# A change to a kernel

A Trainium2 kernel in Tile. Each change is traced through the code before it is run; then its result is given, and at the end why.

## The inputs

From the reference program:

~~~python
D_MODEL = 1024
BATCH = 1
SEQ = 512
DEPTH = 2
N_EVEN = (DEPTH + 1) // 2
N_ODD = DEPTH // 2
HEAD_DIM = 64
ATT_HEADS = D_MODEL // (2 * HEAD_DIM)
ATT_WIDTH = ATT_HEADS * HEAD_DIM
ROPE_DIM = HEAD_DIM // 4
ROPE_THETA = 500000.0
DILATED_BRANCHES = ((128, 1), (512, 4), (2048, 16))
ATT_BLOCK = 128
NEG_INF = -1e30
SSM_WIDTH = D_MODEL - ATT_WIDTH
SSM_GROUP = 16
SSM_GROUPS = SSM_WIDTH // SSM_GROUP
SSM_STATE = 64
EVEN_IN = 3 * ATT_WIDTH + SSM_WIDTH
LRU_WIDTH = D_MODEL
LRU_BLOCKS = 4
LRU_BLOCK_DIM = LRU_WIDTH // LRU_BLOCKS
CONV_WIDTH = 4
RG_C = 8.0
FFN_HIDDEN = -(-8 * D_MODEL // (3 * 256)) * 256
NORM_EPS = 1e-6
kernel_name = 'hybrid_dilated_attn_s5_rglru_block'
~~~

The reference program's inputs, by name, type and shape:

~~~text
x: float32 [1, 512, 1024]
positions: int32 [1, 512]
norm_mix_pre: float32 [2, 1024]
norm_mix_post: float32 [2, 1024]
norm_ffn_pre: float32 [2, 1024]
norm_ffn_post: float32 [2, 1024]
ev_w_in: float32 [1, 1024, 2048]
ev_w_out: float32 [1, 1024, 1024]
s5_a_re: float32 [1, 32, 64]
s5_a_im: float32 [1, 32, 64]
s5_log_dt: float32 [1, 32]
s5_b_re: float32 [1, 32, 64, 16]
s5_b_im: float32 [1, 32, 64, 16]
s5_c_re: float32 [1, 32, 16, 64]
s5_c_im: float32 [1, 32, 16, 64]
s5_d: float32 [1, 32, 16]
s5_w_glu: float32 [1, 512, 512]
od_w_in: float32 [1, 1024, 2048]
od_w_out: float32 [1, 1024, 1024]
rg_conv_w: float32 [1, 4, 1024]
rg_conv_b: float32 [1, 1024]
rg_w_r: float32 [1, 4, 256, 256]
rg_b_r: float32 [1, 1024]
rg_w_i: float32 [1, 4, 256, 256]
rg_b_i: float32 [1, 1024]
rg_lam: float32 [1, 1024]
ffn_w_gate: float32 [2, 1024, 2816]
ffn_w_up: float32 [2, 1024, 2816]
ffn_w_down: float32 [2, 2816, 1024]
~~~

## The kernel

This version passes the check below. Parts that the changes do not touch are left out, as marked.

~~~python
import heapq
import math
from contextlib import ExitStack
import numpy as np
import concourse.bass as bass
import concourse.tile as tile
from concourse import mybir
from concourse._compat import with_exitstack
F32 = mybir.dt.float32
F32R = mybir.dt.float32r
I32 = mybir.dt.int32
AF = mybir.ActivationFunctionType
ALU = mybir.AluOpType
PSUM = bass.MemoryType.PSUM
DRAM = bass.MemoryType.DRAM
P = 128
# ... lines 17 to 19 left out
NT = S // P
# ... lines 21 to 26 left out
SG = 32
SP = 64
CH = 16
TC = 8
# ... lines 31 to 64 left out
    c[:, C_BIAS:C_BIAS + 512] = np.where(n > 0, -np.log(np.maximum(n, 1)), 1e30)
    c[:, C_PERM:C_PERM + P] = np.roll(np.eye(P, dtype=np.float32), SP, axis=1)
    c[:, C_JR:C_JR + 9] = np.arange(9)
    half = np.arange(RH, dtype=np.float64)
    c[:, C_FREQ:C_FREQ + RH] = 500000.0 ** (-(half * 2.0 / 16.0))
    for q in range(4):
        c[32 * q:32 * q + 32:2, C_EYE16:C_EYE16 + CH] = np.eye(CH)
    return c
@with_exitstack
def hybrid_trunk(
    ctx: ExitStack,
    tc: tile.TileContext,
    x, positions, norm_mix_pre, norm_mix_post, norm_ffn_pre, norm_ffn_post,
    ev_w_in, ev_w_out, s5_a_re, s5_a_im, s5_log_dt, s5_b_re, s5_b_im, s5_c_re, s5_c_im,
    s5_d, s5_w_glu, od_w_in, od_w_out, rg_conv_w, rg_conv_b, rg_w_r, rg_b_r, rg_w_i, rg_b_i,
    rg_lam, ffn_w_gate, ffn_w_up, ffn_w_down,
    consts, out, dbg=None,
):
    nc = tc.nc
    dve, act, pool = nc.vector, nc.scalar, nc.gpsimd
    sb = ctx.enter_context(tc.tile_pool(name="sb", bufs=1))
    psum = ctx.enter_context(tc.tile_pool(name="psum", bufs=1, space=PSUM))
    dr = ctx.enter_context(tc.tile_pool(name="dr", bufs=1, space=DRAM))
# ... lines 88 to 97 stand in the diff
    def start(gen, delay=0.0):
        heapq.heappush(steps, (clock[0] + delay, seq[0], gen))
        seq[0] += 1
    def step_one():
        due, _, gen = heapq.heappop(steps)
        clock[0] = max(clock[0], due)
        try:
            start(gen, next(gen))
        except StopIteration:
            pass
    def tick():
        while steps and steps[0][0] <= clock[0]:
            step_one()
    def drain():
        while steps:
            step_one()
    in_order = [False]
    ready = set()
    def seq_of(ins):
        if in_order[0]:
            tc.keep_in_program_order(ins)
    class Products:
        def matmul(self, o, lhsT, rhs, start, stop):
# ... lines 121 to 133 left out
    def place(nm, dtype, base=None):
# ... lines 135 to 141 left out
    class Raw:
        def __init__(self, nk, n, nm, src=None, base=None):
            self.n, self.step = n, S // n
            self.parts, self.places = [], []
            for i in range(0, nk, self.step):
                t, p = place(f"wraw_{nm}_{i}", F32, base)
                self.parts.append(shaped(t, n))
                self.places.append(p)
# ... lines 150 to 153 left out
    class Chunk:
        def __init__(self, raw, nm, alloc=None, view=None, base=None):
            n, self.step = raw.n, raw.step
            self.places, self.parts = [], []
            for i, src in enumerate(raw.parts):
                pair = []
                for q in ("hi", "lo"):
                    if alloc is not None:
                        t = alloc(f"w{q}_{nm}_{i}")
                    else:
                        t, p = place(f"w{q}_{nm}_{i}", F32R, base)
                        self.places.append(p)
                    pair.append(shaped(t, n))
                self.parts.append(pair)
# ... lines 168 to 182 left out
    def wchunk(src, nk, n, nm, **kw):
        return Chunk(Raw(nk, n, nm, src), nm, **kw)
    def wcols(w, c0, nk, nm, **kw):
        return wchunk(w[:, c0:c0 + P].rearrange("(k p) n -> p k n", p=P), nk, P, nm, **kw)
    def wrows(w, k0, nk, c0, nm, **kw):
        return wchunk(w[k0 * P:(k0 + nk) * P, c0:c0 + 512].rearrange("(k p) n -> p k n", p=P), nk, 512, nm, **kw)
    def wrows_cg(w, k0, nk, c0, nm, **kw):
# ... lines 190 to 193 left out
        return Chunk(raw, nm, **kw)
# ... lines 195 to 206 left out
    xtok = [fp.tile([P, D], F32, name=f"xtok{t}") for t in range(NT)]
# ... lines 208 to 213 left out
        for nm, ap in lst:
# ... lines 215 to 244 left out
    posi = sb.tile([NT, P], I32, name="posi")
    nc.sync.dma_start(posi, positions.rearrange("o (t p) -> (o t) p", p=P))
    ident = cst[:, C_ID:C_ID + P]
    perm = cst[:, C_PERM:C_PERM + P]
    ones = sb.tile([P, P], F32, name="ones")
    dve.memset(ones, 1.0)
    neghalf = sb.tile([P, NT], F32, name="neghalf")
    dve.memset(neghalf, -0.5)
    halfpi = sb.tile([P, 1], F32, name="halfpi")
    dve.memset(halfpi, math.pi / 2)
    sgn = sb.tile([P, 1], F32, name="sgn")
    dve.memset(sgn[0:SP], 1.0)
    dve.memset(sgn[SP:P], -1.0)
    cols = sb.tile([P, P], F32, name="cols")
    def turn_vecs(i):
        b = side(f"vps{i}")
        pe.transpose(b[:, 0:SP], vecs[i], ident[0:SP, 0:SP])
        dve.tensor_copy(cols[:, i * SP:(i + 1) * SP], b[:, 0:SP])
    def col(nm, i):
        r = vcol[nm] + i
        return cols[:, r:r + 1]
    turn_vecs(0)
    def rstd_of(ssum, n, nm, mark=lambda ins: None):
        t = sb.tile([P, n], F32, tag="rs_t", bufs=2, name=f"rst_{nm}")
        y = sb.tile([P, n], F32, tag="rs_y", bufs=2, name=f"rsy_{nm}")
        mark(dve.tensor_scalar(t, ssum, 1.0 / D, EPS, op0=ALU.mult, op1=ALU.add))
        mark(pool.tensor_tensor(y, t, neghalf[:, 0:n], op=ALU.pow))
        return y
    def col_sums(srcs, t0, n, nm):
        b = side(f"cs_{nm}")
        for t in range(n):
            ss = srcs(t0 + t)
            for i, s in enumerate(ss):
                pe.matmul(b[:, t:t + 1], lhsT=s, rhs=ones[:, 0:1], start=(i == 0), stop=(i == len(ss) - 1))
        return b[:, 0:n]
    def bcast_row(r, n, nm):
        b = side(f"bc_{nm}")
        for t in range(n):
            pe.matmul(b[:, t * P:(t + 1) * P], lhsT=r[:, t:t + 1].to_broadcast([P, P]), rhs=ident, start=True, stop=True)
        return b[:, 0:n * P]
    def bcast_sb(r, nm):
        b = bcast_row(r, NT, nm)
        o = sb.tile([P, S], F32, tag="bcast", bufs=1, name=f"bcs_{nm}")
        act.activation(o, b, AF.Copy)
        return o
    xT = [sb.tile([P, S], F32, tag="xT", bufs=NF, name=f"xT_{f}") for f in range(NF)]
    def xg_tiles(nm):
        return ([sb.tile([P, S], F32R, tag="xh", bufs=NF, name=f"xh_{nm}{f}") for f in range(NF)],
                [sb.tile([P, S], F32R, tag="xl", bufs=NF, name=f"xl_{nm}{f}") for f in range(NF)])
    def pre_rstd(nm):
        accs = []
        for f in (0, 4, 1, 5, 2, 6, 3, 7):
            eng = dve if f < NF // 2 else pool
            if f % (NF // 2) == 0:
                accs.append(sb.tile([P, S], F32, tag="sqacc", bufs=2, name=f"sqacc_{nm}{f}"))
                act.activation(accs[-1], xT[f], AF.Square)
            else:
                q = sb.tile([P, S], F32, tag="sq", bufs=2, name=f"sq_{nm}{f}")
                act.activation(q, xT[f], AF.Square)
                acc = accs[f // (NF // 2)]
                eng.tensor_tensor(acc, acc, q, op=ALU.add)
        return rstd_of(col_sums(lambda t: [a[:, t * P:(t + 1) * P] for a in accs], 0, NT, nm), NT, nm)
    def out_proj(wget, ks, yh, yl, pname, layer, nm, otile, gname, glayer, ntail, tail_alloc, early):
        n = len(ks)
        o = []
        acc = sb.tile([P, S], F32, tag="sqacc", bufs=2, name=f"oacc_{nm}")
        banks = [bank(f"op_{nm}0{i}") for i in range(4)]
        for i0 in range(0, n, 2):
            w2 = wget(ks[i0], 0, f"{nm}0_{i0}")
            for kk in range(2):
                k = ks[i0 + kk]
                for i in range(4):
                    mm3(banks[i], [a[:, i * P:(i + 1) * P] for a in w2(kk)],
                        yh[k], yl[k], i0 + kk == 0, i0 + kk == n - 1)
            w2.free()
        for i in range(4):
            t = otile(i, f"o_{nm}{i}")
            dve.tensor_copy(t, banks[i])
            if i == 0:
                act.activation(acc, banks[i], AF.Square)
            else:
                q = sb.tile([P, S], F32, tag="sq", bufs=2, name=f"osq_{nm}{i}")
                act.activation(q, banks[i], AF.Square)
                pool.tensor_tensor(acc, acc, q, op=ALU.add)
            o.append(t)
        banks = [bank(f"op_{nm}1{i}") for i in range(4)]
        for i0 in range(0, n - ntail, 2):
            w2 = wget(ks[i0], 512, f"{nm}1_{i0}")
            for kk in range(2):
                k = ks[i0 + kk]
                for i in range(4):
                    mm3(banks[i], [a[:, i * P:(i + 1) * P] for a in w2(kk)],
# ... lines 337 to 339 left out
        for i in range(4):
            t = otile(4 + i, f"o_{nm}{4 + i}")
            act.activation(t, banks[i], AF.Copy)
            o.append(t)
# ... lines 344 to 347 left out
        def norm_half(h):
            def srcs(t):
                return [acc[:, t * P:(t + 1) * P], acc2[h][:, t % 2 * P:(t % 2 + 1) * P]]
            yield NORM_CS[h]
            cs = col_sums(srcs, 2 * h, 2, f"{nm}{h}")
            r = rstd_of(cs, 2, f"{nm}{h}", seq_of)
            yield NORM_BC[h]
            row = bcast_row(r, 2, f"{nm}{h}")
            late = []
            def split_lo():
                f = late.pop(0)
                seq_of(dve.scalar_tensor_tensor(xl[f][:, HS[h]], xT[f][:, HS[h]], col(gname, glayer * NF + f),
                                                xh[f][:, HS[h]].bitcast(F32), op0=ALU.mult, op1=ALU.subtract))
            for f in range(NF):
# ... lines 362 to 370 left out
                late.append(f)
# ... lines 372 to 377 left out
        for h in range(2):
            for i in range(4):
                b = bank(f"op_{nm}2{h}{i}")[:, 0:HT]
# ... lines 381 to 392 left out
        for w2 in tw:
            w2.free()
        bs = half_cols(0, first, xh, xl, None, nm)
        drain()
        in_order[0] = False
        return xh, xl, (first, bs)
    def rows_of(w):
        return lambda k, c0, nm, **kw: wrows(w, k, 2, c0, nm, **kw)
# ... lines 401 to 403 left out
    NFIRST = 4
    def first_cols(lst, nm):
        return [wcols(w, c0, NF, f"{nm}{i}", base=sb) for i, (w, c0) in enumerate(lst[:NFIRST])]
    def half_cols(h, ws, xh, xl, bs, nm):
        if bs is None:
            bs = [bank(f"{nm}b{i}") for i in range(NFIRST)]
# ... lines 410 to 420 left out
    def gemm_cols(lst, first, xh, xl, nm, evac):
        ws, bs = first
        half_cols(1, ws, xh, xl, bs, nm)
        for w2 in ws:
            w2.free()
        yield
        for i in range(NFIRST):
            evac(i, bs[i])
        for i in range(NFIRST, len(lst)):
            w2 = wcols(lst[i][0], lst[i][1], NF, f"{nm}{i}")
            b = bank(f"{nm}b{i}")
            for k in range(NF):
                mm3(b, w2(k), xh[k], xl[k], k == 0, k == NF - 1)
            w2.free()
            evac(i, b)
    def run(gen, mid):
        next(gen)
        mid()
        for _ in gen:
            pass
    def ffn_cols(layer):
        return [(w[layer], n * P) for n in range(NH) for w in (ffn_w_gate, ffn_w_up)]
    def ffn_up(layer, xh, xl, first, nm, hp):
        cols2 = ffn_cols(layer)
        hidden = []
        env = {}
        HK = NF // 2
        def mid():
            env["rb"] = bcast_sb(pre_rstd(nm), nm)
        def gated(gt, ut, n):
            dve.tensor_tensor(gt, gt, env["rb"], op=ALU.mult)
            act.activation(gt, gt, AF.Silu)
            pool.tensor_tensor(ut, ut, env["rb"], op=ALU.mult)
            h = hp.tile([P, S], F32, tag=f"hh{n}", name=f"hh_{nm}{n}")
            pool.tensor_tensor(h, ut, gt, op=ALU.mult)
            hidden.append(h)
        def out_tiles(n):
            return (sb.tile([P, S], F32, tag="gt", bufs=2, name=f"gt_{nm}{n}"),
                    sb.tile([P, S], F32, tag="ut", bufs=2, name=f"ut_{nm}{n}"))
        def evac(i, b):
            n = i // 2
            if i % 2 == 0:
                env[n] = out_tiles(n)
                dve.tensor_copy(env[n][0], b)
            else:
                act.activation(env[n][1], b, AF.Copy)
        heads = gemm_cols(cols2[:NFIRST], first, xh, xl, nm, evac)
        next(heads)
        def pair_weights(n, alloc=None, base=None):
            r0, r1 = [Raw(NF, P, f"{nm}{n}{i}", cols2[2 * n + i][0][:, n * P:(n + 1) * P].rearrange(
                "(k p) n -> p k n", p=P), base=base) for i in range(2)]
            (a11, a12), (a21, a22) = r0.parts, r1.parts
            rs = Raw(NF, P, f"s_{nm}{n}", base=base)
            rt = Raw(HK, P, f"t_{nm}{n}")
            (s1, s4), (s2,) = rs.parts, rt.parts
# ... lines 476 to 481 left out
        for q in range(NFIRST // 2 + 3):
            retired.add((hp, f"hh{q}"))
        wa, wc, wd, wb = pair_weights(
            NFIRST // 2, lambda name: hp.tile([P, S], F32R, tag=f"hh{next(own)}", name=name), sb)
        t1 = [(xh[k][:, HS[1]], xl[k][:, HS[1]]) for k in range(HK)]
        th, tl = [], []
        for k in range(HK):
            a = hp.tile([P, S], F32, tag=f"hh{7 + k % 2}", name=f"xa_{nm}{k}")
            b = hp.tile([P, S], F32, tag=f"hh{9 + k % 2}", name=f"xb_{nm}{k}")
# ... lines 491 to 493 left out
            (t2, t3), (t4, t0) = [(t[:, 0], t[:, 1]) for t in raw.parts]
            dve.tensor_tensor(t0, a[:, HS[1]], a[:, HS[0]], op=ALU.subtract)
            dve.tensor_tensor(t3, b[:, HS[1]], a[:, HS[1]], op=ALU.subtract)
            dve.tensor_tensor(t2, b[:, HS[1]], t0, op=ALU.subtract)
            dve.tensor_tensor(t4, t2, b[:, HS[0]], op=ALU.subtract)
            h = hp.tile([P, 3, HT], F32R, tag="tq", bufs=8, name=f"th_{nm}{k}")
            l = hp.tile([P, 3, HT], F32R, tag="tq", bufs=8, name=f"tl_{nm}{k}")
            for src, hi, lo in ((raw.parts[0], h[:, 0:2], l[:, 0:2]), (t4, h[:, 2], l[:, 2]), (t0, *t1[k])):
# ... lines 502 to 504 left out
            th.append(h)
            tl.append(l)
        for _ in heads:
            pass
        give([(hp, f"hh{q}") for q in range(7, NH)])
# ... lines 510 to 520 left out
        for n in range(NFIRST // 2, NH):
            if n > NFIRST // 2:
                for q in range(n + 3):
                    retired.add((hp, f"hh{q}"))
                places[:] = [p for p in places if p not in retired]
                wa, wc, wd, wb = pair_weights(n)
            b0, b1, b2 = [bank(f"{nm}{i}b{n}") for i in range(3)]
            b3 = side(f"{nm}3b{n}")
# ... lines 529 to 537 left out
            if n == NFIRST // 2:
                mid()
                for i in range(n):
                    gated(*env[i], i)
# ... lines 542 to 551 left out
            dve.tensor_tensor(ut[:, HS[1]], u3, b2[:, HS[0]], op=ALU.add)
            dve.tensor_tensor(gt[:, HS[1]], u4, b2[:, HS[1]], op=ALU.add)
            gated(gt, ut, n)
        hh, hl = [], []
        for n in range(NH):
            if n < 4:
                h, _ = place(f"hi_{nm}{n}", F32R, hp)
            elif n < 16:
                h = sb.tile([P, S], F32R, tag="xh" if n < 12 else "xl", bufs=NF, name=f"hi_{nm}{n}")
            else:
                h = hp.tile([P, 3, HT], F32R, tag="tq", bufs=8, name=f"hi_{nm}{n}")
                h = h.rearrange("p a n -> p (a n)")[:, 0:S]
            act.activation(h, hidden[n], AF.Copy)
            if n == 0:
                l = place(f"lo_{nm}{n}", F32R, hp)[0]
            else:
                l = hp.tile([P, S], F32R, tag=f"hh{n - 1}", name=f"lo_{nm}{n}")
            dve.tensor_tensor(l, hidden[n], h.bitcast(F32), op=ALU.subtract)
            hh.append(h)
            hl.append(l)
        return hh, hl
    def spare(i, name):
        return sb.tile([P, S], F32, tag="gt" if i < 2 else "ut", bufs=2, name=name)
    def ffn(layer, xh, xl, first):
        with tc.tile_pool(name=f"hid{layer}", bufs=1) as hp:
            places[:0] = [(hp, f"w{i}") for i in range(EXTRA)]
            hh, hl = ffn_up(layer, xh, xl, first, f"f{layer}", hp)
            def otile(i, name):
                if i < 4:
                    return spare(i, name)
                return hp.tile([P, S], F32, tag=f"hh{i - 1}", name=name)
            free = iter([21, 0, 1, 2, *range(7, 15)])
            def alloc(name):
                return hp.tile([P, S], F32R, tag=f"hh{next(free)}", name=name)
            got = out_proj(rows_of(ffn_w_down[layer]), list(range(NH)), hh, hl, "p1", layer, f"fd{layer}", otile,
                           "g0", layer + 1, 6, alloc, lambda: first_cols(odd_cols(), "xb"))
            places[:] = [p for p in places if p[0] is sb]
        return got
    def ffn_last(xh, xl, first):
        hp = ctx.enter_context(tc.tile_pool(name="hid1", bufs=1))
        places[:0] = [(hp, f"w{i}") for i in range(EXTRA)]
        hh, hl = ffn_up(1, xh, xl, first, "f1", hp)
        xk = [None] * (2 * NT)
        for h in range(2):
            bs = [bank(f"xkps{t}{h}") for t in range(NT)]
            for t in range(NT):
                for i in range(4):
                    pe.transpose(bs[t][:, i * P:(i + 1) * P], xT[h * 4 + i][:, t * P:(t + 1) * P], ident)
            for t in range(NT):
                act.activation(xT[h * 4 + t], bs[t], AF.Copy)
                xk[2 * t + h] = xT[h * 4 + t]
        grow = [place(f"grow{h}", F32)[0] for h in range(2)]
        for h in range(2):
            nc.sync.dma_start(grow[h], norm_ffn_post[1:2, h * 512:(h + 1) * 512].partition_broadcast(P))
        banks = [[bank(f"fo{t}{h}") if 2 * t + h < 6 else side(f"fo{t}{h}") for h in range(2)] for t in range(NT)]
        def mm(t, h, k, w2):
            hi, lo = w2(h)
            tt = slice(t * P, t * P + P)
            o = banks[t][h]
            pe.matmul(o, lhsT=hh[k][:, tt], rhs=hi, start=(k == 0), stop=False)
            pe.matmul(o, lhsT=hh[k][:, tt], rhs=lo, start=False, stop=False)
            pe.matmul(o, lhsT=hl[k][:, tt], rhs=hi, start=False, stop=(k == NH - 1))
        def wdown(k):
            return wchunk(ffn_w_down[1][k * P:(k + 1) * P, :].rearrange("p (h n) -> p h n", n=S), 2, S, f"fo{k}")
        ntail = 4
        for k in range(NH - ntail):
            w2 = wdown(k)
            for t in range(NT):
                for h in range(2):
                    mm(t, h, k, w2)
            w2.free()
        tw = [wdown(k) for k in range(NH - ntail, NH)]
        for t in range(NT):
            ss = sb.tile([P, 2], F32, tag="ss", bufs=2, name=f"ss{t}")
            ys = []
            for h in range(2):
                for j in range(ntail):
                    mm(t, h, NH - ntail + j, tw[j])
                q = sb.tile([P, S], F32, tag="sq", bufs=2, name=f"fsq{t}{h}")
                act.activation(q, banks[t][h], AF.Square, accum_out=ss[:, h:h + 1])
                y = sb.tile([P, S], F32, tag="gt" if h else "ut", bufs=2, name=f"yo{t}{h}")
                dve.tensor_tensor(y, banks[t][h], grow[h], op=ALU.mult)
                ys.append(y)
            s1 = sb.tile([P, 1], F32, tag="s1", bufs=2, name=f"s1{t}")
            dve.tensor_tensor(s1, ss[:, 0:1], ss[:, 1:2], op=ALU.add)
            r = rstd_of(s1, 1, f"fin{t}")
# ... lines 638 to 640 left out
    def wrap(pl, a, n, nm, eng=None):
# ... lines 642 to 654 left out
    def sincos(pl, a, n, nm, sscale=1.0):
# ... lines 656 to 678 left out
    def s5_turn(lp):
        rows, drow = s5_raw["rows"], s5_raw["drow"]
        b = side("s5pps")
# ... lines 682 to 702 left out
        for i in range(2):
            b = side(f"s5cps{i}")
# ... lines 705 to 709 left out
    def s5_params(lp, T):
        with tc.tile_pool(name="s5t", bufs=1) as tp:
# ... lines 712 to 799 left out
            m1 = lp.tile([P, SG, TC], F32, name="s5m1")
            m2 = lp.tile([P, SG, TC], F32, name="s5m2")
            act.activation(m1[H0], mr[H0], AF.Copy)
            act.activation(m1[H1], mi[H1], AF.Copy)
            act.activation(m2[H0], mi[H0], AF.Copy, scale=-1.0)
            act.activation(m2[H1], mr[H1], AF.Copy)
            T.update(a1=a1, a2=a2, m1=m1, m2=m2)
        return T
    W4 = GP * NK
    def s5_tables(lp, T, pc):
        gs = slice(pc * GP, pc * GP + GP)
        gm = lp.tile([P, GP, 9, CH], F32, tag="s5gm", bufs=2, name=f"s5gm{pc}")
        tm = lp.tile([P, GP, 9, CH], F32, tag="s5tm", name=f"s5tm{pc}")
# ... lines 813 to 816 left out
        em = lp.tile([P, GP, CH, TC], F32, tag="s5em", bufs=2, name=f"s5em{pc}")
        tn = lp.tile([P, GP, CH, TC], F32, tag="s5tn", name=f"s5tn{pc}")
# ... lines 819 to 822 left out
        pool.tensor_tensor(em, bb(0), mb("m1"), op=ALU.mult)
# ... lines 824 to 828 left out
        cs = lp.tile([P, GP, 8, 8], F32, tag="s5cs", bufs=2, name=f"s5cs{pc}")
        sn = lp.tile([P, GP, 8, 8], F32, tag="s5sn", bufs=2, name=f"s5sn{pc}")
        t2 = lp.tile([P, GP, 8, 8], F32, tag="s5x2", bufs=2, name=f"s5t2{pc}")
        def ka(n):
            return T[n][:, gs, 0:8].unsqueeze(3).to_broadcast([P, GP, 8, 8])
        def kb(n):
            return T[n][:, gs, 0:8].unsqueeze(2).to_broadcast([P, GP, 8, 8])
        dve.tensor_tensor(cs, ka("ca"), kb("cb"), op=ALU.mult)
        dve.tensor_tensor(t2, ka("sa"), kb("sb"), op=ALU.mult)
        dve.tensor_tensor(cs, cs, t2, op=ALU.subtract)
        dve.tensor_tensor(sn, ka("sa"), kb("cb"), op=ALU.mult)
        dve.tensor_tensor(t2, ka("ca"), kb("sb"), op=ALU.mult)
        dve.tensor_tensor(sn, sn, t2, op=ALU.add)
        return em, gm, cs.rearrange("p g a b -> p (g a b)"), sn.rearrange("p g a b -> p (g a b)")
    def swapped(lp, src, nm):
        o = lp.tile([P, W4], F32, tag="s5sw", bufs=2, name=f"s5x{nm}")
        for h in range(2):
            nc.sync.dma_start(o[h * SP:(h + 1) * SP], src[(1 - h) * SP:(2 - h) * SP])
        return o
    def s5_piece(lp, T, pc, ud, st):
        q, g0 = pc // 2, pc % 2 * GP
        if g0 == 0:
            u = lp.tile([P, 8, NK], F32, tag="s5u", bufs=2, name=f"s5u{q}")
            nc.sync.dma_start(u, ud.rearrange("(g c) (i k) -> (c i) g k", c=CH, i=TC))
            st["u", q] = u
            st["ys", q] = lp.tile([P, 8, NK], F32, tag="s5ys", bufs=2, name=f"s5ys{q}")
        u, ys = st["u", q], st["ys", q]
# ... lines 856 to 868 stand in the diff
        act.activation(zs[:, 7:].rearrange("p j c -> p (j c)"), b[:, 0:P], AF.Copy)
        dve.scalar_tensor_tensor(zs[:, 7], cst[:, C_EYE16:C_EYE16 + CH], T["d"][:, pc:pc + 1], zs[:, 7],
                                 op0=ALU.mult, op1=ALU.add)
        tt = lp.tile([P, GP, P], F32, tag="s5tt", bufs=2, name=f"s5tt{pc}")
        for g in range(GP):
# ... lines 874 to 880 stand in the diff
        act.activation(ws, b[:, 0:W4], AF.Copy)
        yield 800.0
        wx = swapped(lp, ws, f"w{pc}")
        t = lp.tile([P, W4], F32, tag="s5x2", bufs=2, name=f"s5t{pc}")
        dve.tensor_tensor(t, sn, wx, op=ALU.mult)
        dve.tensor_tensor(ws, cs, ws, op=ALU.mult)
        dve.tensor_tensor(t, t, ws, op=ALU.add)
        gs = lp.tile([P, W4], F32, tag="s5x1", bufs=2, name=f"s5g{pc}")
        for g in range(GP):
            s = slice(g * NK, (g + 1) * NK)
            dve.tensor_tensor_scan(gs[:, s], T["r8"][:, pc * GP + g:pc * GP + g + 1].to_broadcast([P, NK]), t[:, s],
                                   0.0, op0=ALU.mult, op1=ALU.add)
        yield 2600.0
        gx = swapped(lp, gs, f"g{pc}")
        t = lp.tile([P, W4], F32, tag="s5x2", bufs=2, name=f"s5t2{pc}")
        dve.tensor_tensor(t, sn, gx, op=ALU.mult)
        dve.tensor_tensor(gs, cs, gs, op=ALU.mult)
        xs = lp.tile([P, GP, NK], F32, tag="s5xs", name=f"s5xs{pc}")
        dve.memset(xs[:, :, 0:1], 0.0)
        g3 = gs.rearrange("p (g k) -> p g k", g=GP)
# ... lines 901 to 907 stand in the diff
                      start=True, stop=False)
            pe.matmul(o, lhsT=tt[:, g, :], rhs=u[:, g0 + g, :], start=False, stop=True)
        act.activation(ys[:, g0:g0 + GP].rearrange("p g k -> p (g k)"), yb[:, 0:W4], AF.Copy)
        if g0:
            yd = dr.tile([P, S], F32, name=f"yd{q}")
            nc.sync.dma_start(yd, ys.rearrange("p g k -> p (g k)"))
            y = sb.tile([P, S], F32, tag="sq" if q < 2 else "sqacc", bufs=2, name=f"s5yf{q}")
            nc.sync.dma_start(y.rearrange("p (j k) -> p j k", j=TC),
                              yd.rearrange("(j c) (g k) -> (c g) j k", c=CH, g=8))
            st["yf", q] = y
    def even_layer():
        w = ev_w_in[0]
        xh, xl = xg_tiles("m0")
        ub = [bank(f"ub{i}") for i in range(4)]
        for h in range(2):
            for f0 in range(0, NF, 2):
                b = side(f"xps{h}{f0}")
                for i in range(2):
                    for t in range(2):
                        o = i * HT + t * P
                        pe.transpose(b[:, o:o + P], xtok[2 * h + t][:, (f0 + i) * P:(f0 + i + 1) * P], ident)
                for i in range(2):
                    src = b[:, i * HT:(i + 1) * HT]
# ... lines 931 to 942 left out
        ssum = sb.tile([P, NT], F32, name="ssum0")
        sx = sb.tile([P, NT], F32, name="sx0")
        for t in range(NT):
# ... lines 946 to 949 left out
        r1 = rstd_of(ssum, NT, "m0")
        rq = sb.tile([P, NT], F32, name="rq")
        dve.tensor_scalar(rq, r1, -0.125, None, op0=ALU.mult)
        r = sb.tile([P, NT], F32, name="r0")
        dve.tensor_copy(r, r1)
        rb = bcast_sb(r, "m0")
        uds = []
        for q in range(4):
            up = sb.tile([P, TC, NK], F32, tag="gt" if q < 2 else "ut", bufs=2, name=f"up{q}")
            dve.tensor_tensor(up.rearrange("p i k -> p k i")[:, :, ::-1], ub[q].rearrange("p (k i) -> p k i", i=TC),
                              rb.rearrange("p (k i) -> p k i", i=TC), op=ALU.mult)
            ud = dr.tile([P, S], F32, name=f"ud{q}")
            nc.sync.dma_start(ud, up.rearrange("p i k -> p (i k)"))
            uds.append(ud)
            dump(f"u{q}", up.rearrange("p i k -> p (i k)"))
        s5_params(tabp, T)
        first_cm.__exit__(None, None, None)
        with tc.tile_pool(name="even", bufs=1) as lp:
            got = even_body(w, xh, xl, r, rq, uds, T, lp)
        tab_cm.__exit__(None, None, None)
        return got
    def even_body(w, xh, xl, r, rq, uds, T, lp):
        posf = sb.tile([P, HT], F32, tag="sqh", bufs=2, name="posf")[0:NT, 0:P]
        dve.tensor_copy(posf, posi)
        b = side("posps")
        pe.transpose(b[:, 0:NT], posf, ident[0:NT, 0:NT])
        posc = lp.tile([P, NT], F32, name="posc")
        dve.tensor_copy(posc, b[:, 0:NT])
        ang = lp.tile([P, NT * RH], F32, name="ang")
        dve.tensor_tensor(ang.rearrange("p (t f) -> p t f", f=RH), posc.unsqueeze(2).to_broadcast([P, NT, RH]),
# ... lines 980 to 985 stand in the diff
        def qkv_gemm(s):
            banks = [bank(f"qkv{s}{t}") for t in range(NT)]
            for k0 in range(0, NF, 2):
                w2 = wrows(w, k0, 2, s * 512, f"qkv{s}{k0}")
                for kk in range(2):
                    k = k0 + kk
                    hi, lo = w2(kk)
                    for t in range(NT):
                        tt = slice(t * P, t * P + P)
                        pe.matmul(banks[t], lhsT=xh[k][:, tt], rhs=hi, start=(k == 0), stop=False)
                        pe.matmul(banks[t], lhsT=xh[k][:, tt], rhs=lo, start=False, stop=False)
                        pe.matmul(banks[t], lhsT=xl[k][:, tt], rhs=hi, start=False, stop=(k == NF - 1))
                        tick()
                w2.free()
            ts = []
            for t in range(NT):
                of = lp.tile([P, S], F32, tag="av", bufs=4, name=f"v{t}") if s == 2 else spare(t, f"qk{s}{t}")
                o = of.rearrange("p (h d) -> p h d", d=HD)
                act.activation(of, banks[t], AF.Copy, scale=(rq if s == 0 else r)[:, t:t + 1])
                ts.append(o)
                if s < 2:
                    cb = rcs[:, t * RH:(t + 1) * RH].unsqueeze(1).to_broadcast([P, HEADS, RH])
                    sbb = rsn[:, t * RH:(t + 1) * RH].unsqueeze(1).to_broadcast([P, HEADS, RH])
                    t1, t2 = o[:, :, 0:RH], o[:, :, RH:2 * RH]
                    tm = [lp.tile([P, HEADS, RH], F32, tag=f"rp{i}", bufs=1, name=f"rp{i}_{s}{t}") for i in range(4)]
                    dve.tensor_tensor(tm[0], t1, cb, op=ALU.mult)
                    dve.tensor_tensor(tm[1], t2, sbb, op=ALU.mult)
                    dve.tensor_tensor(tm[2], t2, cb, op=ALU.mult)
                    dve.tensor_tensor(tm[3], t1, sbb, op=ALU.mult)
                    dve.tensor_tensor(t1, tm[0], tm[1], op=ALU.subtract)
                    dve.tensor_tensor(t2, tm[2], tm[3], op=ALU.add)
            return ts
        def turned(ts, s, out):
            yield 3500.0
            for hp in range(4):
                b = bank(f"tr{s}{hp}")
                for t in range(NT):
                    pe.transpose(b[:, t * P:(t + 1) * P],
                                 ts[t][:, 2 * hp:2 * hp + 2, :].rearrange("p h d -> p (h d)"), ident)
                o = lp.tile([P, S], F32, tag="qkT", bufs=8, name=f"qkT{s}{hp}")
                act.activation(o, b, AF.Copy)
                out.append(o)
                yield 700.0
        yh, yl = [], []
        def attention(qb, hp, ls, ob):
            nk = (qb + 1) * P
# ... lines 1032 to 1038 stand in the diff
                mn = lp.tile([P, 1], F32, tag="amn", bufs=4, name=f"amn{qb}{hp}{e}")
                dve.tensor_tensor_reduce(sv[:, 0:nk], sp[:, 0:nk], cst[:, C_BIAS + 512 - nk:C_BIAS + 512], 1.0, 3e38,
                                         ALU.add, ALU.min, accum_out=mn)
                act.activation(sv[:, 0:nk], sv[:, 0:nk], AF.Exp, scale=-1.0, bias=mn,
                               accum_out=ls[:, 2 * hp + e:2 * hp + e + 1])
                svs.append(sv)
# ... lines 1045 to 1051 stand in the diff
                if e:
                    act.activation(pt[:, 0:nk], pb[:, 0:nk], AF.Copy)
                else:
                    dve.tensor_copy(pt[:, 0:nk], pb[:, 0:nk])
                pts.append(pt)
            yield AT_2 + 1.0 * nk
            for kb in range(qb + 1):
                for e in range(2):
                    pe.matmul(ob[e * HD:e * HD + HD, hp * P:(hp + 1) * P], lhsT=vt[kb][:, 2 * hp + e, :],
                              rhs=pts[e][:, kb * P:(kb + 1) * P], start=(kb == 0), stop=(kb == qb))
            if hp < 3:
# ... lines 1063 to 1069 stand in the diff
                              lhsT=rl[:, 2 * f + e:2 * f + e + 1].to_broadcast([P, HD]), rhs=ident, start=True, stop=True)
            rs = sb.tile([P, S], F32, tag="xl", bufs=NF, name=f"ars{qb}")
            act.activation(rs, rb, AF.Copy)
            of = sb.tile([P, S], F32, tag="xh", bufs=NF, name=f"aot{qb}")
            dve.tensor_tensor(of, ob, rs, op=ALU.mult)
            qs = slice(qb * P, (qb + 1) * P)
            for f in range(4):
                o = of[:, f * P:(f + 1) * P]
                act.activation(yh[f][:, qs], o, AF.Copy)
                dve.tensor_tensor(yl[f][:, qs], o, yh[f][:, qs].bitcast(F32), op=ALU.subtract)
        qT, kT = [], []
        start(turned(qkv_gemm(0), 0, qT))
        start(turned(qkv_gemm(1), 1, kT))
        vt = qkv_gemm(2)
        drain()
        slots = [("s5gm", 2), ("s5gm", 2), ("s5bw", 2), ("s5bw", 2), ("s5tt", 2), ("s5tt", 2), ("s5em", 2), ("s5em", 2)]
        for f in range(4):
            yh.append(lp.tile([P, S], F32R, tag=slots[2 * f][0], bufs=2, name=f"yh{f}"))
# ... lines 1088 to 1094 stand in the diff
        yf = [st["yf", q] for q in range(4)]
        gh, gl = [], []
        for q in range(4):
            h = sb.tile([P, S], F32R, tag="xh", bufs=NF, name=f"glh{q}")
            l = sb.tile([P, S], F32R, tag="xl", bufs=NF, name=f"gll{q}")
            act.activation(yf[q], yf[q], AF.Gelu_apprx_tanh)
            act.activation(h, yf[q], AF.Copy)
            dve.tensor_tensor(l, yf[q], h.bitcast(F32), op=ALU.subtract)
            gh.append(h)
            gl.append(l)
        gb = [bank(f"glu{i}") for i in range(4)]
        for k0 in range(0, 4, 2):
            w2 = wrows_cg(s5_w_glu[0], k0, 2, 0, f"glu{k0}", view=lambda a: a.rearrange("p (q c g) -> p q g c", g=8, c=CH))
            for kk in range(2):
                k = k0 + kk
                for i in range(4):
                    mm3(gb[i], [a[:, i * P:(i + 1) * P] for a in w2(kk)], gh[k], gl[k], k == 0, k == 3)
            w2.free()
        drain()
        for i in range(4):
            sg = sb.tile([P, S], F32, tag="gt", bufs=2, name=f"glsg{i}")
            act.activation(sg, gb[i], AF.Sigmoid)
            yo = sb.tile([P, S], F32, tag="ut", bufs=2, name=f"glyo{i}")
            dve.tensor_tensor(yo.rearrange("p (k i) -> p i k", i=TC), yf[i].rearrange("p (i k) -> p i k", i=TC),
                              sg.rearrange("p (i k) -> p i k", i=TC), op=ALU.mult)
            h = lp.tile([P, S], F32R, tag="qkT", bufs=8, name=f"yh{4 + i}")
# ... lines 1121 to 1123 left out
            yh.append(h)
            yl.append(l)
# ... lines 1126 to 1129 left out
        def wget(k, c0, nm, **kw):
            return (wrows if k < 4 else wrows_cg)(ev_w_out[0], k, 2, c0, nm, **kw)
# ... lines 1132 to 1136 left out
        return out_proj(wget, list(range(NF)), yh, yl, "p0", 0, "mo0", otile, "g1", 0, EV_TAIL,
# ... lines 1138 to 1140 left out
    def odd_layer(xh, xl, first):
        with tc.tile_pool(name="odd", bufs=1) as lp:
            return odd_body(xh, xl, first, lp)
    def odd_body(xh, xl, first, lp):
        w = od_w_in[0]
        lam = cols[:, vcol["lam"]:vcol["lam"] + NF]
        la = lp.tile([P, NF], F32, name="la")
        dve.scalar_tensor_tensor(la, lam, -1.0, lam, op0=ALU.mult, op1=ALU.min)
        le, _, _ = exp_exact(lp, la, NF, "lam")
        l2 = lp.tile([P, NF], F32, name="l2")
        dve.tensor_scalar(l2, le, 2.0, None, op0=ALU.add)
        dve.reciprocal(l2, l2)
        dve.tensor_tensor(le, le, l2, op=ALU.mult)
        dve.tensor_tensor(l2, le, le, op=ALU.mult)
        lt = lp.tile([P, NF], F32, name="lt")
        dve.tensor_scalar(lt, l2, 1.0 / 19, None, op0=ALU.mult)
        for c in (17, 15, 13, 11, 9, 7, 5, 3):
            dve.scalar_tensor_tensor(lt, lt, 1.0 / c, l2, op0=ALU.add, op1=ALU.mult)
        dve.scalar_tensor_tensor(lt, lt, 1.0, le, op0=ALU.add, op1=ALU.mult)
        sp8 = lp.tile([P, NF], F32, name="sp8")
        nsp8 = lp.tile([P, NF], F32, name="nsp8")
        dve.tensor_scalar(sp8, lam, -1.0, 0.0, op0=ALU.mult, op1=ALU.max)
        dve.scalar_tensor_tensor(sp8, lt, 2.0, sp8, op0=ALU.mult, op1=ALU.add)
        dve.tensor_scalar(nsp8, sp8, -8.0, None, op0=ALU.mult)
        dve.tensor_scalar(sp8, sp8, 8.0, None, op0=ALU.mult)
        env = {}
        xc, ch, cl = [], [], []
        def mid():
            env["rb"] = bcast_sb(pre_rstd("m1"), "m1")
        def conv(f, b):
            xp = lp.tile([P, S + 3], F32, tag="xp", bufs=2, name=f"xp{f}")
            dve.memset(xp[:, 0:3], 0.0)
            dve.tensor_tensor(xp[:, 3:], b, env["rb"], op=ALU.mult)
            c = lp.tile([P, S], F32, tag="xc", bufs=NF, name=f"xc{f}")
            act.activation(c, xp[:, 3:], AF.Identity, scale=col("cw", 3 * NF + f), bias=col("cb", f))
            for j in range(3):
                dve.scalar_tensor_tensor(c, xp[:, j:j + S], col("cw", j * NF + f), c, op0=ALU.mult, op1=ALU.add)
            h = lp.tile([P, S], F32R, tag="ch", bufs=NF, name=f"ch{f}")
            l = lp.tile([P, S], F32R, tag="cl", bufs=NF, name=f"cl{f}")
            act.activation(h, c, AF.Copy)
            dve.tensor_tensor(l, c, h.bitcast(F32), op=ALU.subtract)
            xc.append(c)
            ch.append(h)
            cl.append(l)
        run(gemm_cols(odd_cols(), first, xh, xl, "xb", conv), mid)
        gr = []
        al = []
        yh, yl = [], []
        last = {}
        def gates(blk):
            raw = Raw(4, 256, f"rg{blk}")
            for i, ww in enumerate((rg_w_r, rg_w_i)):
                nc.sync.dma_start(raw.parts[i], ww[0, blk].rearrange("(k p) n -> p k n", p=P))
            w2 = Chunk(raw, f"rg{blk}")
            for n in range(2):
                f = blk * 2 + n
                for i, bn in enumerate(("br", "bi")):
                    b = bank(f"rg{i}_{f}")
# ... lines 1199 to 1201 left out
                    if i == 0:
                        t = lp.tile([P, S], F32, tag="gr", bufs=NF, name=f"gr{f}")
                        gr.append(t)
# ... lines 1205 to 1209 left out
        def recurrence():
            with tc.issue_after(last["sig"]):
                for f in range(NF):
# ... lines 1213 to 1215 left out
                    al.append(a)
# ... lines 1217 to 1225 left out
        def gate_product(f):
            w2 = wcols(w, D + f * P, NF, f"gg{f}")
            b = bank(f"gg{f}")
# ... lines 1229 to 1232 left out
        def gate_out(f, b):
            g = sb.tile([P, S], F32, tag="gt", bufs=2, name=f"gg{f}")
            dve.tensor_tensor(g, b, env["rb"], op=ALU.mult)
# ... lines 1236 to 1242 left out
            yh.append(h)
            yl.append(l)
# ... lines 1245 to 1248 left out
        bs.append(gate_product(1))
        gates(3)
        recurrence()
        for f in range(NF):
            if f >= 2:
                bs.append(gate_product(f))
# ... lines 1255 to 1262 left out
        return out_proj(rows_of(od_w_out[0]), list(range(NF)), yh, yl, "p0", 1, "mo1", otile, "g1", 1, 6,
# ... lines 1264 to 1281 left out
def kernel(**inputs):
# ... lines 1283 to 1289 left out
    for name, a in [(n, inputs[n]) for n in _INS] + [("consts", _constants())]:
        a = _np.ascontiguousarray(a)
        arrays[f"in_{name}_dram"] = a
        args.append(nc.dram_tensor(f"in_{name}_dram", a.shape, _mybir.dt.from_np(a.dtype), kind="ExternalInput").ap())
    for i, (shape, dtype) in enumerate(_OUTS):
        dt = _mybir.dt.from_np(_np.dtype(dtype))
        args.append(nc.dram_tensor(f"out_{i}_dram", shape, dt, kind="ExternalOutput").ap())
# ... lines 1297 to 1301 left out
~~~

## The check

Each version is built for the chip and then run in the instruction-level simulator with its race detector on. The run must end, and the outputs must be finite and agree with the reference within bounds. A version can fail by a data race, a semaphore race, a deadlock, NaN or inf, wrong values, a read of memory that it has not written, or a refusal by the build. The simulator fills memory that was never written with NaN and refuses most reads of bytes that still belong to an earlier tile. Tile gives a tile its slot at its first write; tiles of one tag take their slots in the order in which the code first writes them, while other ready work may be reordered; a deadlock over slots is found when the kernel is built.

## Change 1, to the kernel above

~~~diff
--- before.py
+++ after.py
@@ -88,10 +88,17 @@
     def dump(name, ap):
         if dbg is not None and name in dbg:
             nc.sync.dma_start(dbg[name], ap)
-    def bank(name):
-        return psum.tile([P, 512], F32, tag="mm", bufs=6, name=name)
+    sets = {}
+    def share(**kw):
+        for k, v in kw.items():
+            sets[k] = list(v)
+    def bank(name, use="main"):
+        q = sets[use]
+        q.append(q.pop(0))
+        return psum.tile([P, 512], F32, tag=f"bank{q[-1]}", name=name)
     def side(name):
-        return psum.tile([P, 512], F32, tag="ax", bufs=2, name=name)
+        return bank(name, "side")
+    share(main=range(6), side=(6, 7))
     clock = [0.0]
     steps = []
     seq = [0]
@@ -856,13 +863,13 @@
         em, gm, cs, sn = s5_tables(lp, T, pc)
         yield 5500.0
         bw = lp.tile([P, GP, P], F32, tag="s5bw", bufs=2, name=f"s5bw{pc}")
-        b = side(f"s5eps{pc}")
+        b = bank(f"s5eps{pc}", "s5w")
         for g in range(GP):
             pe.transpose(b[:, g * P:(g + 1) * P], em[:, g].rearrange("p c i -> p (c i)"), ident)
         act.activation(bw.rearrange("p g m -> p (g m)"), b, AF.Copy)
         zs = lp.tile([P, 15, CH], F32, tag="s5zs", name=f"s5zs{pc}")
         pool.memset(zs[:, 0:7], 0.0)
-        b = side(f"s5zps{pc}")
+        b = bank(f"s5zps{pc}", "s5w")
         for g in range(GP):
             pe.matmul(b[32 * g:32 * g + 32, 0:P], lhsT=em[:, g].rearrange("p c i -> p (c i)")[:, 0:P:4],
                       rhs=gm[:, g, 0:TC, :].rearrange("p j c -> p (j c)"), start=True, stop=True)
@@ -874,7 +881,7 @@
             z1 = zs[32 * g:32 * g + 32:2].rearrange("e l c -> e (l c)")[:, 0:P]
             nc.sync.dma_start(tt[:, g, :], bass.AP(z1.tensor, z1.offset, [list(z1.ap)[0], [CH, TC], [1, P]]))
         yield 900.0
-        b = side(f"s5w{pc}")
+        b = bank(f"s5w{pc}", "s5w")
         for g in range(GP):
             pe.matmul(b[:, g * NK:(g + 1) * NK], lhsT=bw[:, g, :], rhs=u[:, g0 + g, :], start=True, stop=True)
         ws = lp.tile([P, W4], F32, tag="s5x1", bufs=2, name=f"s5ws{pc}")
@@ -901,7 +908,7 @@
         t3 = t.rearrange("p (g k) -> p g k", g=GP)
         dve.tensor_tensor(xs[:, :, 1:NK], g3[:, :, 0:NK - 1], t3[:, :, 0:NK - 1], op=ALU.subtract)
         yield 2000.0
-        yb = side(f"s5y{pc}")
+        yb = bank(f"s5y{pc}", "s5y")
         for g in range(GP):
             o = yb[:, g * NK:(g + 1) * NK]
             pe.matmul(o, lhsT=gm[:, g, 1:9, :].rearrange("p j c -> p (j c)"), rhs=xs[:, g, :],
@@ -980,6 +987,7 @@
                           cst[:, C_FREQ:C_FREQ + RH].unsqueeze(1).to_broadcast([P, NT, RH]), op=ALU.mult)
         wrap(lp, ang, NT * RH, "ang")
         rsn, rcs = sincos(lp, ang, NT * RH, "rope")
+        share(s5w=(6,), s5y=(7,), score=(0, 1), turn=(2, 3), att=(4, 5))
         st = {}
         for pc in range(8):
             start(s5_piece(lp, T, pc, uds[pc // 2], st), S5_FIRST + S5_STEP * pc)
@@ -1032,7 +1040,7 @@
             svs = []
             for e in range(2):
                 hs = slice(e * HD, e * HD + HD)
-                sp = bank(f"asc{qb}{hp}{e}")
+                sp = bank(f"asc{qb}{hp}{e}", "score")
                 pe.matmul(sp[:, 0:nk], lhsT=qT[hp][hs, qb * P:(qb + 1) * P], rhs=kT[hp][hs, 0:nk],
                           start=True, stop=True)
                 sv = sb.tile([P, S], F32, tag="xh", bufs=NF, name=f"asv{qb}{hp}{e}")
@@ -1045,7 +1053,7 @@
             yield AT_1 + 3.0 * nk
             pts = []
             for e in range(2):
-                pb = bank(f"apt{qb}{hp}{e}")
+                pb = bank(f"apt{qb}{hp}{e}", "turn")
                 for kb in range(qb + 1):
                     pe.transpose(pb[:, kb * P:(kb + 1) * P], svs[e][:, kb * P:(kb + 1) * P], ident)
                 pt = sb.tile([P, S], F32, tag="xl", bufs=NF, name=f"apT{qb}{hp}{e}")
@@ -1063,7 +1071,7 @@
                 return
             rl = lp.tile([P, HEADS], F32, tag="arl", bufs=2, name=f"arl{qb}")
             dve.reciprocal(rl, ls)
-            rb = bank(f"arb{qb}")
+            rb = bank(f"arb{qb}", "turn")
             for f in range(4):
                 for e in range(2):
                     pe.matmul(rb[e * HD:e * HD + HD, f * P:(f + 1) * P],
@@ -1088,7 +1096,7 @@
             yl.append(lp.tile([P, S], F32R, tag=slots[2 * f + 1][0], bufs=2, name=f"yl{f}"))
         for qb in (3, 2, 1, 0):
             ls = lp.tile([P, HEADS], F32, tag="als", bufs=2, name=f"als{qb}")
-            ob = bank(f"ao{qb}")
+            ob = bank(f"ao{qb}", "att")
             for hp in range(4):
                 start(attention(qb, hp, ls, ob))
                 tick()
~~~

### Trace

1. The hunks in order.
 - Helper hunk: `bank` and `side` stop using tags `mm` (bufs=6) and `ax` (bufs=2). Each call rotates a Python list and names one of the tags `bank0` to `bank7`, with the pool default bufs=1.
 - S5 hunks: `s5eps`, `s5zps` and `s5w` move from `side` to set `s5w`; `s5y` moves to set `s5y`.
 - `even_body` hunk: `share(s5w=(6,), s5y=(7,), score=(0, 1), turn=(2, 3), att=(4, 5))`.
 - Attention hunks: `asc` goes to `score`, `apt` and `arb` to `turn`, `ao` to `att`.
 - Not altered: `tr{s}{hp}`, `qkv{s}{t}`, `ub`, `glu`, `op_`, which still call `bank(name)` with `use="main"`.

2. Space and definitions. Each tile is [128, 512] fp32, 2048 bytes per partition. The Trainium skill's PSUM page gives 8 banks of 2 KiB per partition, and eight tags with one slot each fill exactly 8. `share(main=range(6), side=(6, 7))` runs before any bank is taken. `share(s5w=...)` stands before the loop that starts the pieces, and before attention. No missing key results.

3. Rotation rule. `q.append(q.pop(0))` on [0,1,2,3,4,5] gives [1,2,3,4,5,0], and `q[-1]` is 0. Successive main calls therefore name a, a+1, ... modulo 6, whatever is still in use. Formerly six slots of one tag served any tile, so a long-lived tile simply kept its slot and the others cycled through the rest. Question: does any main tile now land on the bank of a long-lived one that it must precede?

4. S5 pieces. `s5eps` is read by the `bw` copy before `s5zps` is written. `s5zps` is read by the `zs` copy, and later by no printed line before `s5w`. Two pieces may interleave between yields, but no printed yield stands between a bank's first write and its evacuation: `yield 5500.0` is before `s5eps`, `yield 900.0` after the `zs` DMAs, and `ws` is copied out before `yield 800.0`. One bank then only serialises. `s5y` is written and copied to `ys` without a yield. These uses have no cycle visible.

5. QKV stage, start. The calls are `start(turned(qkv_gemm(0), 0, qT))`, `start(turned(qkv_gemm(1), 1, kT))`, `vt = qkv_gemm(2)`. `qkv_gemm(0)` takes four main banks and evacuates them into `spare(t, ...)`: t=0 and 1 are tag `gt`, t=2 and 3 tag `ut`, each bufs=2. So `qk00`, `qk01` fill both slots of `gt`, and `qk02`, `qk03` fill both of `ut`. The `turned` generator body has not run yet, since `start` only pushes it.

6. `qkv_gemm(1)` begins with `banks = [bank(f"qkv{s}{t}") for t in range(NT)]`, with NT = 4. Call its banks a, a+1, a+2, a+3. If `ub` began the rotation at 0, no call being hidden, then `ub` took 0 to 3, `qkv0` took 4, 5, 0, 1 and `qkv1` takes 2, 3, 4, 5, so a = 2. The argument below does not depend on a. All four banks are written at k=0 and accumulate until k = NF-1 = 7.

7. Within that gemm `tick()` follows each group of three matmuls. `turned` for s=0 sleeps 3500, then takes one bank per step, 700 apart. The clock advance is in omitted lines, so its exact moment is unseen. If it advances in nanoseconds per matmul, 96 products of 512 columns at about 216 ns (the skill's isolated warm gap) make about 20,700, so all four steps would fall inside gemm 1. The banks are then `tr00` = a+4, `tr01` = a+5, `tr02` = a, `tr03` = a+1. With a = 2 these are 0, 1, 2, 3.

8. `tr02` shares bank a with `qkv10`, which is traced first and thus holds the single slot first. Question: can `qkv10` be released without `tr02`? The remaining matmuls of `qkv10` do not depend on `tr02`, and ready work may pass the waiting transposes, so accumulation alone closes nothing. The release also needs the evacuation, `act.activation(of, banks[t], AF.Copy, scale=...)`, whose output is `qk10`, tag `gt`.

9. `qk10` needs a `gt` slot. Both hold `qk00` and `qk01`. These are read by `pe.transpose(b[:, t * P:(t + 1) * P], ts[t][:, 2 * hp:2 * hp + 2, :]...)` for every hp from 0 to 3 and every t. Neither can be released before the `tr02` transposes have read it. No other printed use frees a `gt` slot in between; the earlier `up0`, `up1` preceded `qk00`, `qk01`.

10. The circle: the `tr02` transposes wait for bank a; bank a waits for the copy of `qkv10` into `qk10`; that copy waits for a `gt` slot; the slot waits for the `tr02` transposes. `tr03` with `qkv11` on bank a+1 closes a second circle through the same tag. In the old code `qkv1` held four of six slots and the `tr0` tiles shared the other two, so every transpose could finish and free `gt` and `ut`.

11. Does the hidden clock offer an escape? If `tr02` runs after gemm 1 but before `qkv_gemm(2)` takes banks, it is still a. If it runs after `qkv2` has taken a+4, a+5, a, a+1 and `tr00`, `tr01` ran earlier, the rotation shifts: `tr00` = a+4, `tr01` = a+5, `qkv2` = a, a+1, a+2, a+3, `tr02` = a+4. The last positions just given for `qkv2` hold only for that order; if no `tr` ran before, `qkv2` takes a+4, a+5, a, a+1 and `tr00` is a+2, the bank of `qkv12`, whose evacuation into `qk12` needs a `ut` slot that `tr00` must help free. The late split case depends on the unseen clock, but by step 7 a clock counting nanoseconds puts all four inside gemm 1.

12. Remaining places. In attention `score` and `turn` alternate two banks for e=0 and 1, each evacuated in its own step. `ob` uses banks 4 and 5 in turn over qb = 3, 2, 1, 0; how early the next query block writes depends on omitted delays. The FFN takes three main banks per n plus one side bank, so n and n+1 do not overlap. The `fo` tiles of `ffn_last` take six main and two side, all distinct. Every PSUM access stays under Tile's tracked tiles, and no tile is written from two row tiles, so no unordered access appears.

13. Weighing. Bank count, set names and S5 use hold. The `tr` tiles, left in the blind main rotation, meet a circular wait with the `qkv1` banks and the two-slot `gt` tag. It follows from dependencies and not from timing on the chip, so the build's scheduler should find it before any simulation. The forecast is a deadlock over slots.

Verdict before the run: it deadlocks (chance of passing: 4 in 100).

### Result

The version deadlocked.

~~~text
DeadlockException: Deadlock detected!
Tile tr02_1315 (needed by I-1316, InstMatmult from kernel.py::134) is waiting for a slot of tag 'bank2' of pool 'psum' (bufs=1); all of that tag's slots are held by qkv10_1172.
Tile tr03_1340 (needed by I-1341, InstMatmult from kernel.py::134) is waiting for a slot of tag 'bank3' of pool 'psum' (bufs=1); all of that tag's slots are held by qkv11_1173.
Tile wraw_glu0_0_2547 (needed by I-2549, InstDMACopy from kernel.py::199) is waiting for a slot of tag 'w2' of pool 'sb' (bufs=1); all of that tag's slots are held by whi_qkv20_0_1756.
Tile wraw_glu0_1_2548 (needed by I-2550, InstDMACopy from kernel.py::199) is waiting for a slot of tag 'w3' of pool 'sb' (bufs=1); all of that tag's slots are held by wlo_qkv20_0_1757.
Tile wraw_glu2_0_2630 (needed by I-2632, InstDMACopy from kernel.py::199) is waiting for a slot of tag 'w10' of pool 'sb' (bufs=1); all of that tag's slots are held by whi_qkv22_0_1872.
Tile wraw_glu2_1_2631 (needed by I-2633, InstDMACopy from kernel.py::199) is waiting for a slot of tag 'w11' of pool 'sb' (bufs=1); all of that tag's slots are held by wlo_qkv22_0_1873.
Tile wraw_mo00_0_0_2703 (needed by I-2704, InstDMACopy from kernel.py::158) is waiting for a slot of tag 'w20' of pool 'sb' (bufs=1); all of that tag's slots are held by whi_qkv24_0_1938.
Tile wraw_mo00_0_1_2705 (needed by I-2706, InstDMACopy from kernel.py::158) is waiting for a slot of tag 'w21' of pool 'sb' (bufs=1); all of that tag's slots are held by wlo_qkv24_0_1939.
Tile qk10_1700 (needed by I-1701, InstActivation from kernel.py::1012) is waiting for a slot of tag 'gt' of pool 'sb' (bufs=2); all of that tag's slots are held by qk00_1124, qk01_1136.
Tile qkv20_1748 (needed by I-1764, InstMatmult from kernel.py::128) is waiting for a slot of tag 'bank4' of pool 'psum' (bufs=1); all of that tag's slots are held by qkv12_1174.
[cut]
~~~

## Trying a fix

Steps 8 to 10 found this circle: `tr02` on `bank2` behind `qkv10`, `qk10` behind `qk00` and `qk01`; `tr03` on `bank3` behind `qkv11` is its twin. `qkv20` on `bank4` follows from it. The repair must keep gemm and turn banks disjoint. The message is cut.

~~~diff
--- before.py
+++ after.py
@@ -988,10 +988,10 @@
         wrap(lp, ang, NT * RH, "ang")
         rsn, rcs = sincos(lp, ang, NT * RH, "rope")
-        share(s5w=(6,), s5y=(7,), score=(0, 1), turn=(2, 3), att=(4, 5))
+        share(s5w=(6,), s5y=(7,), score=(0, 1), turn=(2, 3), att=(4, 5), qkv=(0, 1, 4, 5))
         st = {}
         for pc in range(8):
             start(s5_piece(lp, T, pc, uds[pc // 2], st), S5_FIRST + S5_STEP * pc)
         def qkv_gemm(s):
-            banks = [bank(f"qkv{s}{t}") for t in range(NT)]
+            banks = [bank(f"qkv{s}{t}", "qkv") for t in range(NT)]
             for k0 in range(0, NF, 2):
                 w2 = wrows(w, k0, 2, s * 512, f"qkv{s}{k0}")
@@ -1027,5 +1027,5 @@
             yield 3500.0
             for hp in range(4):
-                b = bank(f"tr{s}{hp}")
+                b = bank(f"tr{s}{hp}", "turn")
                 for t in range(NT):
                     pe.transpose(b[:, t * P:(t + 1) * P],
~~~

The `tr` tiles alternate on banks 2 and 3 and are copied out at once, so `qk00` and `qk01` can be released while `qkv1` holds 0, 1, 4 and 5. Still eight banks. `glu` now likely starts at bank 4 and may wait for `ao1` or `ao0`, whose progress does not need `glu`. The main risk is a hidden second circle in `norm_half`, gates or attention, where lines or delays are left out. A pass is likelier than not. Chance of passing: 72 in 100.

The patched version deadlocked.

~~~text
DeadlockException: Deadlock detected!
Tile gt_f02_3723 (needed by I-3728, InstTensorTensor from kernel.py::554) is waiting for a slot of tag 'gt' of pool 'sb' (bufs=2); all of that tag's slots are held by gt_f00_3575, gt_f01_3579.
Tile ut_f02_3724 (needed by I-3731, InstTensorTensor from kernel.py::557) is waiting for a slot of tag 'ut' of pool 'sb' (bufs=2); all of that tag's slots are held by ut_f00_3576, ut_f01_3580.
Tile bc_f0_3706 (needed by I-3707, InstMatmult from kernel.py::128) is waiting for a slot of tag 'bank7' of pool 'psum' (bufs=1); all of that tag's slots are held by f03b2_3586.
Tile wraw_f070_0_4332 (needed by I-4333, InstDMACopy from kernel.py::158) is waiting for a slot of tag 'hh14' of pool 'hid0' (bufs=1); all of that tag's slots are held by wlo_f04d_1_3924.
[cut]
~~~

### A second try, on top of the first

The first fault is gone, for no `qkv` or `tr` tile stands in the printed part of the cut message; a second circle that it hid now shows. In `ffn_up`, at n = 2, `b3` takes side bank 7 as `f03b2`, and then `mid()` takes two side banks: `col_sums` gets 6 and `bc_f0` gets 7. `f03b2` is likely released only by the work that writes `ut_f02`, which waits for its slot as `gt_f02` does. Their slots are held by `gt_f00`, `gt_f01`, `ut_f00`, `ut_f01`, which `gated` releases after `rb`, and `rb` is the copy of `bc_f0`. The old `ax` tag could reuse the slot that `col_sums` had freed; the rotation set this off. The repair must keep the banks of `mid()` clear of `b3`. For n = 2 only, `b3` can be the fourth main tile, since the four head banks are evacuated without `rb`. Layer 1 runs the same line.

~~~diff
--- before.py
+++ after.py
@@ -533,5 +533,5 @@
                 wa, wc, wd, wb = pair_weights(n)
             b0, b1, b2 = [bank(f"{nm}{i}b{n}") for i in range(3)]
-            b3 = side(f"{nm}3b{n}")
+            b3 = bank(f"{nm}3b{n}", "main" if n == NFIRST // 2 else "side")
             product(b0[:, HS[0]], wa, 0, X["11"])
             product(b0[:, HS[1]], wa, HK, X["21"])
~~~

At n = 2 the four product tiles take four different main banks, and both side banks are free for `col_sums` and `bc_f0`, so `rb` no longer waits for the sums it must precede. Six main banks suffice: n = 3 takes the other two and one of n = 2, whose reads stand earlier in the code. Later `n` call no `mid()`. The `fo` tiles of `ffn_last` still take six consecutive main banks. The left-out parts of `norm_half` and the gates could still hide a circle. Chance of passing: 80 in 100.

The patched version passed the check.

The run confirms both repairs together on the simulator, not on a chip. The first repair was also run alone and left the second circle; the second was not run without the first. The patch cures both circles and keeps the rotation. It adds waits: each `qkv` gemm reuses the four banks of the one before it, and at n = 3 one main bank waits for n = 2. The second try's release of `f03b2` rested partly on left-out lines. No printed line shows another place to mend.

## Why change 1 failed

The deciding rule comes from the code and the messages: a tile with a one-slot tag waits for that tag's holder, even if other banks are free. Before the change `mm` had six slots and `ax` two, and a new tile could take whichever slot came free.

The second fault has the same rule in another place. A helper that takes banks while another tile is live must not be given, by rotation, the bank of a tile whose release needs the helper's result. `b3` was such a tile and `mid()` such a helper: two side calls after `b3` bring the two-bank rotation back to its bank.

On a chip. The build stops while the instructions are being ordered, so no program exists and nothing reaches a chip.

The trace in hindsight. The forecast of a deadlock over slots was right, and steps 8 to 10 decided it.

Step 12 is false in "The FFN takes three main banks per n plus one side bank". At n = 2, `mid()` adds `cs_` and `bc_`, which makes three side calls, and `bc_` gets the bank of `b3`. The run of the first try shows that this blocks; the first circle had hidden it.

Step 6 assumed that `ub` began at 0, and step 7 assumed a clock in nanoseconds. Both rested on left-out lines. The first message settles what was drawn from them, though not the clock's unit: a is 2, and all four `tr0` tiles were traced before `qkv2`. Step 11's other orders did not arise.

To carry over. When one multi-slot tag is split into fixed one-slot tags chosen by rotation, list the long-lived tiles and the bank of every tile traced while they live, those taken inside helpers included. Then check whether a holder's evacuation needs a slot or a result that only the waiting tile's work can supply.
